# A change to a kernel

A Trainium2 kernel in raw Bass. Each change is traced through the code before it is run; then its result is given, and at the end why.

## The inputs

From the reference program:

~~~python
D_MODEL = 1024
BATCH = 1
SEQ = 1024
DEPTH = 2
DEC_BATCH = 8
DEC_SEQ = 8
PAST_LEN = 1024
PAGE_SIZE = 128
N_SB_LAYERS = (DEPTH + 1) // 2
N_RET_LAYERS = DEPTH // 2
H_A = 8
HD_A = 64
W_A = H_A * HD_A
SB_BIAS_INIT = -6.0
H_B = 4
DK_B = 128
DV_B = 128
F_B = H_B * DK_B
W_B = H_B * DV_B
H_C = 4
DK_C = 256
DV_C = 512
QK_C = H_C * DK_C
W_C = H_C * DV_C
W_EVEN_IN = 4 * W_A + 2 * F_B + 2 * W_B
W_EVEN_MIX = W_A + W_B
W_ODD_IN = 2 * QK_C + 2 * W_C
SPLITS_EVEN = (W_A, 2 * W_A, 3 * W_A, 4 * W_A, 4 * W_A + F_B, 4 * W_A + 2 * F_B, 4 * W_A + 2 * F_B + W_B)
SPLITS_ODD = (QK_C, 2 * QK_C, 2 * QK_C + W_C)
Q_BLOCK = 128
HGRN_CHUNK = 64
RET_CHUNK = 128
ROPE_BASE = 10000.0
NORM_EPS = 1e-6
kernel_name = 'stickbreak_hgrn2_retention_decoder_step'
_drawn_inputs = setup_inputs
def setup_inputs(seed: int = 0) -> dict:
    key = jax.random.key(seed)
    ks = jax.random.split(key, 17)
    f32 = jnp.float32
    n_pages = PAST_LEN // PAGE_SIZE
    n_used = DEC_BATCH * n_pages
    n_pool = (5 * n_used + 3) // 4
    nrm = jax.random.normal
    x_prompt = nrm(ks[0], (BATCH, SEQ, D_MODEL), f32)
    x_sample = nrm(ks[1], (DEC_BATCH, DEC_SEQ, D_MODEL), f32)
    cache_k = nrm(ks[2], (N_SB_LAYERS, n_pool, PAGE_SIZE, H_A, HD_A), f32)
    cache_v = nrm(ks[3], (N_SB_LAYERS, n_pool, PAGE_SIZE, H_A, HD_A), f32)
    page_table = jax.random.permutation(ks[4], n_pool)[:n_used].reshape(DEC_BATCH, n_pages).astype(jnp.int32)
    state_hgrn = 0.5 * nrm(ks[5], (N_SB_LAYERS, DEC_BATCH, H_B, DK_B, DV_B), f32)
    state_ret = 0.5 * nrm(ks[6], (N_RET_LAYERS, DEC_BATCH, H_C, DK_C, DV_C), f32)
    norm_g = 1.0 + 0.1 * nrm(ks[7], (DEPTH, D_MODEL), f32)
    w_in_even = nrm(ks[8], (N_SB_LAYERS, D_MODEL, W_EVEN_IN), f32) * D_MODEL ** -0.5
    w_out_even = nrm(ks[9], (N_SB_LAYERS, W_EVEN_MIX, D_MODEL), f32) * W_EVEN_MIX ** -0.5
    q_norm_g = 1.0 + 0.1 * nrm(ks[10], (N_SB_LAYERS, HD_A), f32)
    k_norm_g = 1.0 + 0.1 * nrm(ks[11], (N_SB_LAYERS, HD_A), f32)
    sb_logit_bias = SB_BIAS_INIT + 0.1 * nrm(ks[16], (N_SB_LAYERS, H_A), f32)
    hgrn_lower_bounds = 0.5 * nrm(ks[12], (N_SB_LAYERS + 1, F_B), f32)
    hgrn_out_norm_g = 1.0 + 0.1 * nrm(ks[13], (N_SB_LAYERS, DV_B), f32)
    w_in_odd = nrm(ks[14], (N_RET_LAYERS, D_MODEL, W_ODD_IN), f32) * D_MODEL ** -0.5
    w_out_odd = nrm(ks[15], (N_RET_LAYERS, W_C, D_MODEL), f32) * W_C ** -0.5
    return {'x_prompt': x_prompt, 'x_sample': x_sample, 'cache_k': cache_k, 'cache_v': cache_v,
            'page_table': page_table, 'state_hgrn': state_hgrn, 'state_ret': state_ret,
            'norm_g': norm_g, 'w_in_even': w_in_even, 'w_out_even': w_out_even,
            'q_norm_g': q_norm_g, 'k_norm_g': k_norm_g, 'sb_logit_bias': sb_logit_bias,
            'hgrn_lower_bounds': hgrn_lower_bounds,
            'hgrn_out_norm_g': hgrn_out_norm_g, 'w_in_odd': w_in_odd, 'w_out_odd': w_out_odd}
def setup_inputs(seed=0):
    import zlib
    import numpy as np
    out = dict(_drawn_inputs(seed))
    spreads = {}
    factors = {'q_norm_g': 64.0, 'sb_logit_bias': 64.0, 'cache_k': 8.0, 'cache_v': 8.0}
    for name, (base, spread) in spreads.items():
        noise = np.random.default_rng([zlib.crc32(name.encode()), seed]).standard_normal(out[name].shape)
        drawn = base * np.exp(spread * noise) if base else spread * noise
        out[name] = __import__('jax').numpy.asarray(drawn.astype(out[name].dtype))
    for name, factor in factors.items():
        out[name] = (out[name] * factor).astype(out[name].dtype)
    return out
~~~

## The kernel

This version passes the check below. Parts that the changes do not touch are left out, as marked.

~~~python
from contextlib import ExitStack, contextmanager
from dataclasses import dataclass
import numpy as np
import concourse.bass as bass
from concourse import mybir
F32 = mybir.dt.float32
F32R = mybir.dt.float32r
I32 = mybir.dt.int32
ACT = mybir.ActivationFunctionType
ALU = mybir.AluOpType
AX_X = mybir.AxisListType.X
P = 128
D = 1024
KD = D // P
TP = 1024
NS, LS = 8, 8
TS = NS * LS
T = TP + TS
NT = TP // P + 1
HA, DA = 8, 64
WA = HA * DA
HB, DB = 4, 128
WB = HB * DB
HC, DK, DV = 4, 256, 512
WC = HC * DV
# ... lines 26 to 32 left out
WBLK = 256
# ... lines 34 to 44 left out
def by_head(x):
    full = x.rearrange("f t -> (f t)")
    nr = x.shape[0] // (HC * P)
    prompt = full[0:x.shape[0] * TP].rearrange("(h p c r t) -> h p c r t", p=P, h=HC, r=nr, t=P)
    sample = full[x.shape[0] * TP:].rearrange("(p h r t) -> h p r t", p=P, h=HC, r=nr)
    return prompt, sample
def rows_of(t):
    return P if t < NT - 1 else TS
UNITS = {"norm": NT, "copy": NT, "silu_tm": NT, "silu": 12, "plain": 12, "rotary": 12}
# ... lines 54 to 56 left out
NBANK = 6
NSTAGE = 3
NX = 4
_held = {}
@dataclass
class OutFirst:
    mix_fm: object
# ... lines 64 to 70 stand in the diff
        even = tag == "even"
        out = None if even else OutFirst(*_held.pop("out0"))
        bank = [ctx.enter_context(nc.psum_tensor(f"{tag}_bank{i}", [P, 512], F32)) for i in range(NBANK)]
        turn = [ctx.enter_context(nc.psum_tensor(f"{tag}_turn{i}", [P, 4, P], F32)) for i in range(2)]
# ... lines 75 to 81 stand in the diff
        rstd = sb("rstd", [P, NT])
        gain = sb("gain", [P, KD])
        ident = sb("ident", [P, P])
        eps = sb("eps", [P, 1])
        raw = sb("raw", [P, 2, KD // 2, WBLK])
        w_hi = sb("w_hi", [P, NSLOT, KD, WBLK], F32R)
        w_lo = sb("w_lo", [P, NSLOT, KD, WBLK], F32R)
        if even:
            stage_tm = sb("stage_tm", [P, NSTAGE, 2 * WBLK])
        if even:
            stage_fm = sb("stage_fm", [P, 2, T])
            negative = _held["negative"] = nc.dram_tensor("sig_neg_fm", (WB, T), F32).ap()
            square = sb("square", [P, D])
            lower = square[0:TS, 0:2 * WBLK]
            qk_gain = sb("qk_gain", [P, 2, DA])
            head_sq = sb("head_sq", [P, 2, 2 * WBLK])
            head_ss = sb("head_ss", [P, 2, HA])
            head_std = sb("head_std", [P, 2, HA])
# ... lines 100 to 108 stand in the diff
            stage_tm = shared[:, 0:ntm].rearrange("p (s n) -> p s n", s=NSTAGE)
            rot = shared[:, ntm:ntm + nrot].rearrange("p (s n) -> p s n", s=4)
            mix = shared[:, 0:2 * KD * P].rearrange("p (s c n) -> p s c n", s=2, c=KD)
# ... lines 112 to 118 stand in the diff
            even_hi, even_split, odd_hi, odd_split = sem("even_hi"), sem("even_split"), sem("odd_hi"), sem("odd_split")
            m_hi_done, m_split = sem("m_hi"), sem("m_split")
            o_full, added, summed, chunk_used, table_in = sem("o_full"), sem("added"), sem("summed"), sem("chunk_used"), sem("table_in")
            mix_cols = out.mix_fm.rearrange("(c p) t -> p c t", p=P)
            ow_rows = out.weight.rearrange("(c p) n -> p c n", p=P)
        const_in = sem("const_in")
        x_load = [sem(f"x_load{i}") for i in range(nx)]
        sumsq_done, std_done, rstd_done, diag_done = sem("sumsq"), sem("std"), sem("rstd"), sem("diag")
        turned, hi_done, lo_done = sem("turned"), sem("hi"), sem("lo")
        raw_in = [sem("raw0"), sem("raw1")]
        w_hi_done, w_split, w_used = sem("w_hi"), sem("w_split"), sem("w_used")
        w_at_hand = sem("w_at_hand")
# ... lines 131 to 137 stand in the diff
            sem("hsq"), sem("hss"), sem("hstd"), sem("hrstd"), sem("hn"))
        NBLK = 2 * sum(n for _, n, _ in segments)
        NCONST = 16 * (4 if even else 2)
        w_rows = weight.rearrange("(c p) n -> p c n", p=P)
        block = ctx.enter_context(nc.Block())
        def starts():
            at = dict(pair=0, unit=0, tm=0, fm=0, norm=0, staged=0)
            for kind, n, place in segments:
                yield kind, n, place, dict(at)
# ... lines 147 to 165 left out
        def _(sp):
# ... lines 167 to 171 left out
            if even:
# ... lines 173 to 175 left out
                for t in range(NT):
                    if t >= nx:
                        sp.wait_ge(turned, 2 * (t - nx + 1))
                    sp.dma_start(x_in[0:rows_of(t), t % nx, :], x_of(t)).then_inc(x_load[t % nx], 16)
# ... lines 180 to 184 left out
            else:
# ... lines 186 to 190 left out
                for c in range(KD):
                    if c >= NRAW:
                        sp.wait_ge(*split_by(c - NRAW))
                    sp.dma_start(oraw[:, c % NRAW, :], ow_rows[:, c, :]).then_inc(oraw_in[c % NRAW], 16)
                    if c < 2:
                        load_mix(c)
                    if c == 2:
                        load_consts()
                for t in range(2, NT):
# ... lines 200 to 207 stand in the diff
            with sp.Fori(2, NBLK) as b:
                for half in range(2):
# ... lines 210 to 215 stand in the diff
                for half in range(2):
                    r = raw[:, half, :, :]
                    hi = w_hi[:, slot, half * 4:half * 4 + 4, :]
# ... lines 219 to 224 left out
            def load_residual(t):
                if t >= 2:
                    pool.wait_ge(y_left[t % 2], 16 * (t // 2))
                    pool.wait_ge(turned, 2 * (t - 2) + 2)
                pool.dma_start(x_in[0:rows_of(t), t % 2, :], out.x_of(t)).then_inc(res_in[t % 2], 16)
# ... lines 230 to 254 left out
        def _(pe):
# ... lines 256 to 279 left out
            def unit(kind, at, it, sub, u):
                pe.wait_ge(free, it * UNITS[kind] + (at["unit"] + u + 1))
                of = bank[(at["unit"] + sub * UNITS[kind] + u) % NBANK]
# ... lines 283 to 388 left out
        def _(act):
# ... lines 390 to 399 left out
            def act_unit(kind, place, at, it, sub, u):
                j = u % 6
                r = rows_of(u) if kind in BY_TOKEN else P
                src = bank[(at["unit"] + sub * UNITS[kind] + u) % NBANK]
# ... lines 404 to 522 left out
            for kind, n, place, at in starts():
                with two_by_two(act, n) as pairs:
                    for it, sub in pairs:
                        for u in range(UNITS[kind]):
# ... lines 527 to 533 stand in the diff
            if not even:
                act.wait_ge(y_left[0], 16 * (NT // 2 + 1))
                act.wait_ge(y_left[1], 16 * (NT // 2))
        @block.vector
        def _(dve):
            nc.vector.memset(eps[:], EPS).then_inc(eps_set, 1)
            dve.sem_inc(head_ss_done, 2)
            dve.sem_inc(staged, 1)
            dve.sem_inc(folded, 1)
            def gain_and_split(t):
                r = rows_of(t)
                for k in range(2):
# ... lines 546 to 550 left out
                    if t == NT - 1:
                        lo = slice(t * P, T)
                        dve.wait_ge(lo_done, 2 * t + 2 * k + 1)
                        dve.tensor_copy(h_hi[:, 4 * k:4 * k + 4, T:T + TS], h_lo[:, 4 * k:4 * k + 4, lo].bitcast(F32)).then_inc(lo_done, 1)
            heads = lambda x: x.rearrange("p (h d) -> p h d", d=DA)
            def dve_unit(kind, at, it, sub, u, norm_segments):
                s, j = divmod(u, 6)
                r = rows_of(u) if kind in BY_TOKEN else P
                src = bank[(at["unit"] + sub * UNITS[kind] + u) % NBANK]
# ... lines 560 to 676 left out
class Pages:
    def __init__(self, nc, ctx, cache_k, cache_v, page_table):
        sb = lambda n, s, d=F32: ctx.enter_context(nc.sbuf_tensor(n, s, d))
        self.NU = 2 * NPAGE
        self.table = sb("page_table", [1, NS * NPAGE], I32)
        self.k = [sb(f"k_page{i}", [P, self.NU, WA]) for i in range(2)]
        self.v = [sb(f"v_page{i}", [P, self.NU, WA]) for i in range(2)]
        self.table_in = nc.alloc_semaphore("table_in")
        self.k_in = [[nc.alloc_semaphore(f"k_in{i}{g}") for g in range(NPAGE)] for i in range(2)]
        self.v_in = [nc.alloc_semaphore(f"v_in{i}") for i in range(2)]
        self.page_table = page_table
        self.cache_k, self.cache_v = (c.rearrange("g t h d -> g t (h d)") for c in (cache_k, cache_v))
# ... lines 689 to 691 left out
    def load(self, sp, step, keys):
        i = step % 2
        cache, dst = (self.cache_k, self.k[i]) if keys else (self.cache_v, self.v[i])
        for u in range(self.NU):
            entry = (2 * step + u % 2) * NPAGE + u // 2
            page = sp.value_load(self.table[0:1, entry:entry + 1], min_val=0, max_val=cache.shape[0] - 1)
            sp.dma_start(dst[:, u, :], cache[bass.ds(page, 1)].rearrange("a t n -> (a t) n")).then_inc(
                self.k_in[i][u // 2] if keys else self.v_in[i], 16)
class FirstHead:
    NM = 7
    def __init__(self, nc, ctx, q_fm, sig_fm, neg_fm, bounds, masks):
        sb = lambda n, s, d=F32: ctx.enter_context(nc.sbuf_tensor(f"first_{n}", s, d))
        sem = lambda n: nc.alloc_semaphore(f"first_{n}")
        self.place = sb("place", [P, 6 * 8 * P])
        self.f, self.k, self.q, self.qd, self.e = (self.place[:, i * T:(i + 1) * T] for i in range(5))
        self.mask = sb("mask", [P, 6, 32], I32)
        self.ab, self.diff, self.half = sb("ab", [P, 2, HB]), sb("diff", [P, 2, HB]), sb("half", [P, 2, HB])
        self.lb, self.om = self.half[:, 0, :], self.half[:, 1, :]
        self.ab_in, self.f_in, self.k_in, self.q_in, self.mask_in = (sem(n) for n in ("ab_in", "f_in", "k_in", "q_in", "mask_in"))
        self.prep, self.f_done, self.k_done, self.qd_done, self.e_done = sem("prep"), sem("f"), sem("k"), sem("qd"), sem("e")
        self.of = q_fm, sig_fm, neg_fm, bounds, masks
    def load(self, sp):
        q_fm, sig_fm, neg_fm, bounds, masks = self.of
        sp.dma_start(self.ab[:], bounds.rearrange("e (h k) -> k e h", k=P), allow_slow_non_contiguous=True).then_inc(self.ab_in, 16)
        sp.dma_start(self.f, sig_fm[0:P, :]).then_inc(self.f_in, 16)
        sp.dma_start(self.k, neg_fm[0:P, :]).then_inc(self.k_in, 16)
        sp.dma_start(self.q, q_fm[0:P, :]).then_inc(self.q_in, 16)
        for g in range(4):
            sp.dma_start(self.mask[32 * g:32 * g + 32, :, :], masks[0:32, 2:8, 0:32]).then_inc(self.mask_in, 16)
    def gates(self, nc, h, f, k):
        nc.scalar.activation(f, f, ACT.Identity, scale=self.om[:, h:h + 1], bias=self.lb[:, h:h + 1]).then_inc(self.f_done, 1)
        nc.scalar.activation(k, k, ACT.Copy, scale=self.om[:, h:h + 1]).then_inc(self.k_done, 1)
    def blocks(self, f, e, j):
        at, n = 0, T
# ... lines 726 to 744 left out
def attend_prompt(nc, q_tm, k_tm, v_tm, gate_fm, bias_dram, mix_fm, consts, pages, first):
    with nc.cleanup_on_exit(), ExitStack() as ctx:
        sb = lambda n, s, d=F32: ctx.enter_context(nc.sbuf_tensor(f"ap_{n}", s, d))
        sem = lambda n: nc.alloc_semaphore(f"ap_{n}")
        NQ = 512
# ... lines 750 to 753 left out
        ident, tri, mask = sb("ident", [P, P]), sb("tri", [P, P]), sb("mask", [P, P])
        at, spot = 0, []
# ... lines 756 to 758 left out
        qk_in = spot[0].rearrange("p (a c n) -> p a c n", a=2, c=8)
        v_in, v = spot[1].rearrange("p (c n) -> p c n", c=8), sb("v", [P, 8, P])
# ... lines 761 to 770 left out
        steps = [(e, half, kb, lo) for half, kb, lo in head_steps for e in range(2)]
# ... lines 772 to 775 left out
        run = [2 * (1 - half) + e for e, half, _, _ in steps]
        const_in = sem("const_in")
        qk_load, v_load, gate_load = sem("qk_load"), sem("v_load"), sem("gate_load")
        turned, turn_hi, turn_read = sem("turned"), sem("turn_hi"), sem("turn_read")
# ... lines 780 to 978 left out
def attend_samples(nc, q_tm, k_tm, v_tm, gate_fm, bias_dram, mix_fm, consts, pages, first):
    with nc.cleanup_on_exit(), ExitStack() as ctx:
        sb = lambda n, s, d=F32: ctx.enter_context(nc.sbuf_tensor(f"as_{n}", s, d))
        sem = lambda n: nc.alloc_semaphore(f"as_{n}")
        ps = lambda n, s: ctx.enter_context(nc.psum_tensor(f"as_{n}", s, F32))
# ... lines 984 to 991 left out
        ident, ones = sb("ident", [P, P]), sb("ones", [P, P])
# ... lines 993 to 995 left out
        qk_in = spot[0:TS, :, :]
# ... lines 997 to 999 left out
        k_page, v_page, k_in, v_in = pages.k, pages.v, pages.k_in, pages.v_in
# ... lines 1001 to 1008 left out
        first_in, const_in = sem("first_in"), sem("const_in")
# ... lines 1010 to 1012 left out
        turned = sem("turned")
# ... lines 1014 to 1020 left out
        NFIRST, NCONST = 16 * 5, 16 * 5
# ... lines 1022 to 1047 left out
        def _(pool):
# ... lines 1049 to 1052 left out
            with pool.Fori(0, NTURN) as it:
                for i in range(2):
                    pool.wait_ge(new_logits, 2 * it + 1)
                    for s in range(2):
                        for e in range(2):
                            rows = slice(DA * e, DA * e + DA)
                            at = e * 2 * LS + s
                            dst = q_now[i][rows, :, s, at:at + 2 * LS - 1:2]
# ... lines 1061 to 1286 left out
        first = FirstHead(nc, ctx, q_fm, sig_fm, neg_fm, bounds, consts["level_mask"])
        attend_now(nc, first, *_held.pop("attend"))
        hgrn_now(nc, first, q_fm, sig_fm, neg_fm, v_tm, gate_fm, out_gain, state_in, state_prompt, state_samples, mix_fm, consts)
def hgrn_now(nc, first, q_fm, sig_fm, neg_fm, v_tm, gate_fm, out_gain, state_in, state_prompt, state_samples, mix_fm, consts):
    with nc.cleanup_on_exit(), ExitStack() as ctx:
        sb = lambda n, s, d=F32: ctx.enter_context(nc.sbuf_tensor(f"hg_{n}", s, d))
        two = lambda n, s: [sb(f"{n}{i}", s) for i in range(2)]
        four = lambda n, s: [sb(f"{n}{h}", s) for h in range(HB)]
        sem = lambda n: nc.alloc_semaphore(f"hg_{n}")
        ps = lambda n, s: ctx.enter_context(nc.psum_tensor(f"hg_{n}", s, F32))
        NM, NCH, NG = first.NM, TP // P, 2
# ... lines 1298 to 1303 left out
        ident, ones = sb("ident", [P, P]), sb("ones", [P, P])
# ... lines 1305 to 1307 left out
        f, k, q, qd, e = (rest_of(n, x) for n, x in (("f", first.f), ("k", first.k), ("q", first.q), ("qd", first.qd), ("e", first.e)))
        v, gate, s0 = four("v", [P, NT, P]), four("gate", [P, T]), four("s0", [P, NS, P])
# ... lines 1310 to 1316 left out
        on, mix = sb("on", [P, 4 * P]), sb("mix", [P, T])
        const_in, eps_set, cleared, zeroed = sem("const_in"), sem("eps_set"), sem("cleared"), sem("zeroed")
        sig_in, neg_in = ([None] + [sem(f"{n}{h}") for h in range(1, HB)] for n in ("sig_in", "neg_in"))
        q_in = [first.q_in] + [sem(f"q_in{h}") for h in range(1, HB)]
        v_in, gate_in, s0_in = ([sem(f"{n}{h}") for h in range(HB)] for n in ("v_in", "g_in", "s_in"))
# ... lines 1322 to 1324 left out
        turned, held, updates, updates_s, state_done = sem("turned"), sem("held"), sem("updates"), sem("updates_s"), sem("state")
# ... lines 1326 to 1330 left out
        NCONST = 16 * 4
        order = [(h, s - APART * h) for s in range(APART * (HB - 1) + NLEV) for h in range(HB) if 0 <= s - APART * h < NLEV]
# ... lines 1333 to 1418 left out
        def _(act):
# ... lines 1420 to 1434 left out
            def squares(h, g):
                src, _, tok = outputs_of(g)
# ... lines 1437 to 1481 left out
        def _(dve):
# ... lines 1483 to 1506 left out
            def finish(h, g):
                src, _, tok = outputs_of(g)
# ... lines 1509 to 1556 left out
        def _(pe):
# ... lines 1558 to 1594 left out
            def rest(h):
# ... lines 1596 to 1645 left out
                pe.wait_ge(s0_in[h], 16)
                out = outputs_of(NG)[0]
                pe.matmul(out, v[h][0:TS, NT - 1, :], scores_s[h % 2][:], start=True, stop=True)
                for c in range(NS):
                    mm = pe.matmul(out[:, c * LS:c * LS + LS], s0[h][:, c, :], qd[h][:, TP + c * LS:TP + c * LS + LS],
                                   start=False, stop=True, skip_group_check=True)
                mm.then_inc(o_done, 1)
                yield
                sums(h, NG)
            run(level, rest)
# ... lines 1656 to 1666 stand in the diff
        ps = lambda n, s: ctx.enter_context(nc.psum_tensor(f"rt_{n}", s, F32))
        NCH, J, R = TP // P, DK // P, DV // P
# ... lines 1669 to 1675 stand in the diff
        o = [ps("o0", [P, DV]), ps("o1", [P, DV])]
        u = [ps("u0", [P, DV]), ps("u1", [P, DV])]
        tr = ps("tr", [P, R, P])
        yp = [ps("y0", [P, 512]), ps("y1", [P, 512])]
# ... lines 1680 to 1699 stand in the diff
        m_hi, m_lo = sb("m_hi", [P, 2, R, P], F32R), sb("m_lo", [P, 2, R, P], F32R)
        ms = sb("ms", [P, R, 2 * TS], F32R)
        raw = sb("raw", [P, R, D])
        w_hi, w_lo = sb("w_hi", [P, R, D], F32R), sb("w_lo", [P, R, D], F32R)
        y = sb("y", [P, NT, D])
        y_r, raw_r = y[:].bitcast(F32R), raw[:].bitcast(F32R)
        vs_hi, vs_lo = (raw_r[0:TS, r:r + 2, :].rearrange("t a n -> t (a n)").rearrange("t (h n) -> t h n", h=HC) for r in (0, 2))
# ... lines 1707 to 1716 stand in the diff
        table_s_in = sem("table_s_in")
        eps_set, picked, first_qd = sem("eps_set"), sem("picked"), sem("first_qd")
        scm_done, scm_rounded, scm_split = sem("scm"), sem("scm_rounded"), sem("scm_split")
        kt_done, kd_rounded, kd_split = sem("kt"), sem("kd_rounded"), sem("kd_split")
        v_rounded, v_split, qd_done = sem("v_rounded"), sem("v_split"), sem("qd")
        o_done, u_done, us_done = sem("o"), sem("u"), sem("us")
        sq_done, ln_done, rs_done, gated, state_done, s1_done = (sem(n) for n in ("sq", "ln", "rs", "gated", "state", "s1"))
        tr_done, m_rounded, m_split = sem("tr"), sem("m_rounded"), sem("m_split")
        w_rounded, w_split_d, w_split_p, w_used = sem("w_rounded"), sem("w_split_d"), sem("w_split_p"), sem("w_used")
        full, added, summed = sem("full"), sem("added"), sem("summed")
        s1_left = [sem(f"s1_left{i}") for i in range(2)]
        state_left, y_left = sem("state_left"), sem("y_left")
        block = ctx.enter_context(nc.Block())
# ... lines 1730 to 1736 stand in the diff
            if n % SEQS == 2:
                units.append(("samples", n // SEQS))
        unit_of = {x: m for m, x in enumerate(units)}
        outs = [(n // NCH, t) for n in range(NSTEP) for t in ((6, NT - 1) if n % NCH == 6 else (n % NCH,))]
        out_of = {x: i for i, x in enumerate(outs)}
        def turned_in(n):
            if n == 0:
                return []
            more = [unit_of["samples", (n - 1) // SEQS]] if (n - 1) % SEQS == 2 else []
# ... lines 1746 to 1762 left out
        def _(sp):
            def load_qk(n):
                h, c = divmod(n, NCH)
                for dst, src in ((q, q_cols), (k, k_cols)):
                    sp.dma_start(dst[:, n % NQ], src[h, :, c]).then_inc(qk_in[n % NQ], 16)
            def load_v(n):
                h, c = divmod(n, NCH)
                sp.dma_start(v[:, n % NV], v_rows[c * P:c * P + P, h]).then_inc(v_in[n % NV], 16)
            def load_g(n):
                h, c = divmod(n, NCH)
# ... lines 1773 to 1779 stand in the diff
                    sp.dma_start(g_s[s * ROWS:(s + 1) * ROWS, grp, :], g_rows[at:at + ROWS, h]).then_inc(gs_in[grp], 16)
            def load_raw(h):
                for r in range(R):
# ... lines 1783 to 1804 stand in the diff
            load_y(1)
            load_gs(0, 1)
            for n in range(NSTEP):
                h, c = divmod(n, NCH)
                if n + NQ < NSTEP:
                    sp.wait_ge(kt_done, n + 1)
                    sp.wait_ge(qd_done, qd_until(n))
                    load_qk(n + NQ)
                if n + NV < NSTEP:
# ... lines 1814 to 1819 stand in the diff
                    sp.dma_start(state_prompt[h].rearrange("(j k) v -> k j v", k=P), state[:]).then_inc(state_left, 16)
                sp.wait_ge(s1_done, J * (n + 1))
                sp.dma_start(state_samples[c, h].rearrange("(j k) v -> k j v", k=P), s1[n % 2][:]).then_inc(s1_left[n % 2], 16)
                if n % SEQS >= 2 and n + 2 < NSTEP:
                    sp.wait_ge(o_done, unit_of["samples", n // SEQS] + 1)
                    for x in (n + 2, n + 3, n + 4) if n % SEQS == 2 else (n + 4,):
                        load_s0(x)
# ... lines 1827 to 1831 left out
                if n == NCH - 1:
                    for seq in range(NS):
                        sp.wait_ge(stacked[seq], NSTACK)
                        sp.wait_ge(stacked_k[seq], NSTACK)
                    load_y(NT - 1)
# ... lines 1837 to 1842 stand in the diff
                    sp.wait_ge(w_split_p, R // 2 * (h + 1))
                    load_raw(h + 1)
            for h, t in outs[-NT:]:
                sp.wait_ge(added, 2 * out_of[h, t] + 2)
                sp.dma_start(y_of(t), y[0:rows_of(t), t, :]).then_inc(y_left, 16)
            sp.wait_ge(state_left, 16 * HC)
            for i in range(2):
                sp.wait_ge(s1_left[i], 16 * NSTEP // 2)
            sp.wait_ge(y_left, 16 * NT)
        @block.gpsimd
        def _(pool):
# ... lines 1854 to 1857 left out
            def stack_keys(seq):
                rows, grp = slice(seq * LS, seq * LS + LS), seq // SEQS
                for part, ks in enumerate((ks_hi, ks_hi, ks_lo)):
                    pool.dma_start(k_stack[stack_rows(seq, part), grp].bitcast(F32), ks[rows].bitcast(F32)).then_inc(stacked_k[seq], 16)
            for n in range(NSTEP):
                h, c = divmod(n, NCH)
                if c:
                    pool.wait_ge(qk_in[n % NQ], 32 * (n // NQ) + 32)
                    if n >= 2:
                        pool.wait_ge(o_done, unit_of["step", n - 2] + 1)
                    nc.gpsimd.tensor_tensor(qd[:, n % 2], q[:, n % NQ], q_dec[:, h].unsqueeze(1).to_broadcast([P, J, P]),
                                            ALU.mult).then_inc(qd_done, 1)
                pool.wait_ge(v_rounded, n + 1)
                nc.gpsimd.tensor_tensor(v_lo[:, n % 2], v[:, n % NV], v_hi[:, n % 2].bitcast(F32), ALU.subtract).then_inc(v_split, 1)
                if n == 0:
                    pool.wait_ge(first_ks_hi, HC)
# ... lines 1874 to 1882 stand in the diff
                elif n < NS:
                    stack_keys(n)
# ... lines 1885 to 1889 left out
        def _(pe):
            kt_s = lambda h: yp[h // 2][0:TS, h % 2 * DK:(h % 2 + 1) * DK].rearrange("t (j n) -> t j n", j=J)
# ... lines 1892 to 1895 left out
            def scores(n):
                pe.wait_ge(qk_in[n % NQ], 32 * (n // NQ) + 32)
                if n:
                    pe.wait_ge(kd_split, n)
# ... lines 1900 to 1906 stand in the diff
                if m:
                    pe.wait_ge(m_split, m)
# ... lines 1909 to 1915 stand in the diff
            def sample_outputs(h, grp):
                m = unit_of["samples", h * NGRP + grp]
                pe.wait_ge(gated, m - 1)
                for s in range(SEQS):
                    pe.wait_ge(s0_in[s], 16 * (h * NGRP + grp + 1))
                rows, out = slice(grp * ROWS, (grp + 1) * ROWS), o[m % 2]
                for s in range(SEQS):
                    pe.matmul(out[s * ROWS:(s + 1) * ROWS, :], scm_s[rows, h, rows], v_s[rows, h], start=True, stop=False,
# ... lines 1924 to 1929 left out
            def product_out(h, t):
# ... lines 1931 to 1938 left out
                for half in range(2):
# ... lines 1940 to 1942 left out
                    else:
                        pe.wait_ge(first_ks, HC)
# ... lines 1945 to 1953 left out
            pe.wait_ge(table_in, NTABLE)
            scores(0)
            pe.wait_ge(smp_qk, 32)
            for h in range(HC):
                for j in range(J):
                    mm = pe.matmul(u[0][0:TS, h * TS:(h + 1) * TS], k_s[:, h, j], q_s[:, h, j], start=(h == 0 and j == 0), stop=(j == J - 1),
                                   skip_group_check=True)
# ... lines 1961 to 1967 stand in the diff
                h, c = divmod(n, NCH)
                i, m = n % 2, unit_of["step", n]
# ... lines 1970 to 1998 left out
                if n < NCH:
                    pe.wait_ge(stacked[n], NSTACK)
                    pe.wait_ge(stacked_k[n], NSTACK)
                grp, rows = c // SEQS, slice(c % SEQS * ROWS, c % SEQS * ROWS + 3 * LS)
                for j in range(J):
                    pe.wait_ge(state_done, J * n + j + 1)
                    pe.matmul(u[j][:], k_stack[rows, grp, h, j], v_stack[rows, grp, h], start=True, stop=True,
                              tile_position=(c % SEQS * ROWS, 0)).then_inc(us_done, 1)
                for x in outs_in(n):
                    product_out(*x)
                for x in samples_before:
                    pe.wait_ge(picked, SEQS)
# ... lines 2011 to 2017 left out
        def _(act):
            flat = lambda x: x.rearrange("p a b -> p (a b)")
# ... lines 2020 to 2030 stand in the diff
                act.wait_ge(v_in[n % NV], 16 * (n // NV) + 16)
                if n >= 2:
                    act.wait_ge(u_done, J * (n - 1))
                nc.scalar.copy(v_hi[:, n % 2], v[:, n % NV]).then_inc(v_rounded, 1)
                act.wait_ge(scm_done, n + 1)
                nc.scalar.activation(kd_hi[:, n % 2], kt, ACT.Copy, scale=k_dec[:, h:h + 1]).then_inc(kd_rounded, 1)
                nc.scalar.copy(scm_hi[:, n % 2], scm[:, n % 2]).then_inc(scm_rounded, 1)
            def norm(m):
# ... lines 2039 to 2044 left out
                nc.scalar.activation(ss[:, at], ss[:, at], ACT.Ln, scale=1.0 / DV, bias=eps[:]).then_inc(ln_done, 1)
                act.wait_ge(ln_done, m + 1)
                nc.scalar.activation(rs[:, at], ss[:, at], ACT.Exp, scale=-0.5).then_inc(rs_done, 1)
            def round_mix(m):
# ... lines 2049 to 2053 left out
                hi, _, src = parts_of(m)
# ... lines 2055 to 2072 left out
            for h in range(HC):
                act.wait_ge(first_kt, HC)
                src = yp[h // 2][0:TS, h % 2 * DK:(h % 2 + 1) * DK].rearrange("t (j n) -> t j n", j=J)
# ... lines 2076 to 2099 left out
        def _(dve):
# ... lines 2101 to 2122 left out
            def split_mix(m):
                hi, lo, src = parts_of(m)
# ... lines 2125 to 2148 left out
            for h in range(HC):
                src = yp[h // 2][0:TS, h % 2 * DK:(h % 2 + 1) * DK].rearrange("t (j n) -> t j n", j=J)
# ... lines 2151 to 2206 left out
def shape_tables():
# ... lines 2208 to 2233 left out
    decay = np.stack([np.where(rel >= 0, np.exp(np.maximum(rel, 0) * g), 0) for g in lg], 1)
# ... lines 2235 to 2238 left out
    flat = lambda x: x.reshape(x.shape[0], -1)
# ... lines 2240 to 2244 left out
def build(nc, a, o, consts):
# ... lines 2246 to 2250 left out
    k_p, v_p, k_s, v_s = (tm2(o[n]) for n in ("k_prompt", "v_prompt", "k_sample", "v_sample"))
# ... lines 2252 to 2260 left out
    x_of = lambda t: x_p[t * P:t * P + P] if t < NT - 1 else x_s
# ... lines 2262 to 2275 left out
    def head_fm(x, first=0):
# ... lines 2277 to 2285 left out
def make(nc, arrays):
    a = {n: nc.dram_tensor(f"in_{n}", arrays[f"in_{n}"].shape, mybir.dt.from_np(arrays[f"in_{n}"].dtype),
                           kind="ExternalInput").ap() for n in INPUTS}
    consts = {n[6:]: nc.dram_tensor(n, v.shape, mybir.dt.from_np(v.dtype), kind="ExternalInput").ap()
# ... lines 2290 to 2304 left out
~~~

## The check

Each version is built for the chip and then run in the instruction-level simulator with its race detector on. The run must end, and the outputs must be finite and agree with the reference within bounds. A version can fail by a data race, a semaphore race, a deadlock, NaN or inf, wrong values, a read of memory that it has not written, or a refusal by the build. The simulator fills memory that was never written with NaN and refuses most reads of bytes that still belong to an earlier tile.

## Change 1, to the kernel above

~~~diff
--- before.py
+++ after.py
@@ -64,7 +64,52 @@
     weight: object
     x_of: object
     y_of: object
-def project_in(nc, tag, x_of, gain_dram, weight, segments, consts, qk_gain_dram=None):
+class Ahead:
+    N, NQ, NV, NS0 = 4 * T + 2 * T + 2 * D, 3, 3, 3
+    def __init__(self, nc, ctx, q_fm, k_fm, v_tm, state_in, tables):
+        sem = lambda n: nc.alloc_semaphore(f"ahead_{n}")
+        self.place = ctx.enter_context(nc.sbuf_tensor("ahead_place", [P, self.N], F32))
+        self.k_dec = ctx.enter_context(nc.sbuf_tensor("ahead_k_dec", [P, HC], F32))
+        self.table_in, self.q_dec_in = sem("table_in"), sem("q_dec_in")
+        self.qk_in, self.v_in = [sem(f"qk_in{i}") for i in range(self.NQ)], [sem(f"v_in{i}") for i in range(self.NV)]
+        self.s0_in = [sem(f"s0_in{i}") for i in range(NS // 2)]
+        self.left_tm = [sem(f"left_tm{i}") for i in range(NSTAGE)]
+        self.of = q_fm, k_fm, v_tm, state_in, tables
+    def at(self, first, n):
+        return self.place[:, first:first + n]
+    def in_projection(self):
+        stage_rot = self.at(0, 4 * T).rearrange("p (s a t) -> p s a t", s=2, a=2)
+        return stage_rot, self.at(4 * T, T), self.at(5 * T, T), self.at(6 * T, 2 * D).rearrange("p (s n) -> p s n", s=2)
+    def in_retention(self):
+        qk, v = DK // P * P, DV
+        steps = lambda x: x.rearrange("p (n j t) -> p n j t", n=self.NQ, t=P)
+        q, k = steps(self.at(0, 3 * qk)), steps(self.at(3 * qk, 3 * qk))
+        v = self.at(6 * qk, 3 * DV).rearrange("p (n v) -> p n v", n=self.NV)
+        per_head = lambda x: x.rearrange("p (h t) -> p h t", h=HC)
+        decay, q_dec = per_head(self.at(3072, 512)), per_head(self.at(3584, 512))
+        ident, scm = self.at(6400, P), self.at(4096, 2 * P).rearrange("p (i n) -> p i n", i=2)
+        s0 = [self.at(first, 2 * DV).rearrange("p (j v) -> p j v", v=DV) for first in (4352, 5376, 7552)]
+        qd = self.at(6528, 512).rearrange("p (i j t) -> p i j t", i=2, t=P)
+        qd_s = self.at(7040, 512).rearrange("p (h j t) -> p h j t", h=HC, t=TS)
+        return q, k, v, decay, q_dec, ident, scm, s0, qd, qd_s
+    def load(self, sp):
+        q_fm, k_fm, v_tm, state_in, tables = self.of
+        q, k, v, decay, q_dec, ident, _, s0, _, _ = self.in_retention()
+        flat = lambda x: x.rearrange("p a b -> p (a b)")
+        for dst, src in ((ident, tables[:, 0:P]), (flat(decay), tables[:, P:5 * P]), (self.k_dec[:], tables[:, 15 * P:])):
+            sp.dma_start(dst, src).then_inc(self.table_in, 16)
+        for n in range(3):
+            for dst, src in ((q, q_fm), (k, k_fm)):
+                sp.dma_start(dst[:, n], by_head(src)[0][0, :, n]).then_inc(self.qk_in[n], 16)
+            sp.dma_start(v[:, n], v_tm[n * P:n * P + P, 0:DV]).then_inc(self.v_in[n], 16)
+            sp.dma_start(s0[n], state_in[n, 0].rearrange("(j k) v -> k j v", k=P)).then_inc(self.s0_in[n], 16)
+        sp.dma_start(flat(q_dec), tables[:, 5 * P:9 * P]).then_inc(self.q_dec_in, 16)
+def project_in(nc, tag, *args):
+    if tag == "even":
+        project_in_now(nc, tag, None, *args)
+    else:
+        _held["odd"] = args
+def project_in_now(nc, tag, ahead, x_of, gain_dram, weight, segments, consts, qk_gain_dram=None):
     with nc.cleanup_on_exit(), ExitStack() as ctx:
         sb = lambda n, s, d=F32: ctx.enter_context(nc.sbuf_tensor(f"{tag}_{n}", s, d))
         sem = lambda n: nc.alloc_semaphore(f"{tag}_{n}")
@@ -75,7 +120,7 @@
         h_hi = sb("h_hi", [P, KD, T + TS], F32R)
         h_lo = sb("h_lo", [P, KD, T], F32R)
         nx = NX if even else 2
-        x_in = sb("x_in", [P, nx, D])
+        x_in = sb("x_in", [P, nx, D]) if even else ahead.in_projection()[3]
         diag = sb("diag", [P, 2, P])
         ssum = sb("ssum", [P, NT])
         std = sb("std", [P, NT])
@@ -100,9 +145,7 @@
             head_rstd = sb("head_rstd", [P, 2, HA])
             head_n = sb("head_n", [P, 2, 2 * WBLK])
         else:
-            stage_rot = sb("stage_rot", [P, 2, 2, T])
-            cos = sb("cos", [P, T])
-            sin = sb("sin", [P, T])
+            stage_rot, cos, sin, _ = ahead.in_projection()
             ntm, nrot = NSTAGE * 2 * WBLK, 4 * 364
             shared = sb("shared", [P, ntm + nrot])
             flat = lambda x: x.rearrange("p s c n -> p (s c n)").rearrange("p (c n) -> p c n", n=D)
@@ -112,7 +155,7 @@
             m_hi, m_lo = sb("m_hi", [P, 2, KD, P], F32R), sb("m_lo", [P, 2, KD, P], F32R)
             square, lower = stage_rot[:, 0, 0, 0:D], x_in[0:TS, 0, 0:2 * WBLK]
             ow_hi, ow_lo = flat(w_hi[:]), flat(w_lo[:])
-            oraw = stage_rot[:].rearrange("p s a t -> p (s a t)")[:, 0:KD // 2 * D].rearrange("p (c n) -> p c n", n=D)
+            oraw = ahead.at(0, KD // 2 * D).rearrange("p (c n) -> p c n", n=D)
             NRAW = KD // 2
             oraw_in = [sem(f"oraw{i}") for i in range(NRAW)]
             mix_in, res_in, y_left = ([sem(f"{n}{i}") for i in range(2)] for n in ("mix", "res", "y_left"))
@@ -131,7 +174,7 @@
         full, lowered, folded = sem("full"), sem("lowered"), sem("folded")
         free = sem("free")
         staged = sem("staged")
-        left_tm = [sem(f"left_tm{i}") for i in range(NSTAGE)]
+        left_tm = [sem(f"left_tm{i}") for i in range(NSTAGE)] if even else ahead.left_tm
         left_fm = [sem("left_fm0"), sem("left_fm1")]
         eps_set = sem("eps_set")
         head_sq_done, head_ss_done, head_std_done, head_rstd_done, head_n_done = (
@@ -200,8 +243,8 @@
                     load_mix(t)
                     if t in (3, 4):
                         load_raw(0, t - 3)
-                sp.dma_start(cos[:], consts["cos"]).then_inc(table_in, 16)
-                sp.dma_start(sin[:], consts["sin"]).then_inc(table_in, 16)
+                sp.dma_start(cos, consts["cos"]).then_inc(table_in, 16)
+                sp.dma_start(sin, consts["sin"]).then_inc(table_in, 16)
                 for half in range(2):
                     sp.wait_ge(w_split, half + 1)
                     load_raw(1, half)
@@ -210,6 +253,15 @@
                     sp.wait_ge(w_split, 2 * b + half - 1)
                     sp.dma_start(raw[:, half, :, :],
                                  w_rows[:, half * 4:half * 4 + 4, bass.ds(b * WBLK, WBLK)]).then_inc(raw_in[half], 16)
+            if not even:
+                for i in range(2):
+                    sp.wait_ge(left_fm[i], 48 * HC + 16)
+                    sp.wait_ge(y_left[i], 16 * (NT // 2 + 1 - i))
+                for i in range(NSTAGE):
+                    sp.wait_ge(left_tm[i], 32 * (WC // (2 * WBLK)) * NT // NSTAGE + 16)
+                sp.wait_ge(turned, 2 * NT)
+                sp.wait_ge(staged, 12 * HC + 1)
+                ahead.load(sp)
         @block.gpsimd
         def _(pool):
             def split_slot(turn_of_slots, slot):
@@ -527,7 +579,7 @@
                             act_unit(kind, place, at, it, sub, u)
             tm = sum(n * UNITS[k] for k, n, _ in segments if k in BY_TOKEN)
             fm = sum(n * {"silu": 4, "plain": 8, "rotary": 2}.get(k, 0) for k, n, _ in segments)
-            for i in range(NSTAGE):
+            for i in range(NSTAGE if even else 0):
                 act.wait_ge(left_tm[i], 32 * (tm // NSTAGE) + 16)
             for i in range(2):
                 act.wait_ge(left_fm[i], (16 if even else 48) * (fm // 2) + 16)
@@ -1656,11 +1708,15 @@
 def project_out(nc, tag, mix_fm, weight, x_of, y_of):
     if tag == "out0":
         _held["out0"] = (mix_fm, weight, x_of, y_of)
-    else:
-        retention_out(nc, *_held.pop("retention"), weight, x_of, y_of)
+        return
+    q_fm, k_fm, v_tm, _, state_in, _, _, _, consts = args = _held.pop("retention")
+    with nc.cleanup_on_exit(), ExitStack() as ctx:
+        ahead = Ahead(nc, ctx, q_fm, k_fm, v_tm, state_in, consts["ret_p"])
+        project_in_now(nc, "odd", ahead, *_held.pop("odd"))
+        retention_out(nc, ahead, *args, weight, x_of, y_of)
 def retention(nc, *args):
     _held["retention"] = args
-def retention_out(nc, q_fm, k_fm, v_tm, g_tm, state_in, state_prompt, state_samples, mix_fm, consts, weight, x_of, y_of):
+def retention_out(nc, ahead, q_fm, k_fm, v_tm, g_tm, state_in, state_prompt, state_samples, mix_fm, consts, weight, x_of, y_of):
     with nc.cleanup_on_exit(), ExitStack() as ctx:
         sb = lambda n, s, d=F32: ctx.enter_context(nc.sbuf_tensor(f"rt_{n}", s, d))
         sem = lambda n: nc.alloc_semaphore(f"rt_{n}")
@@ -1669,7 +1725,7 @@
         NGRP, SEQS = 2, NS // 2
         ROWS = SEQS * LS
         NSTEP = HC * NCH
-        NQ, NV = 3, 3
+        NQ, NV = ahead.NQ, ahead.NV
         gamma = [1.0 - 2.0 ** (-5 - h) for h in range(HC)]
         sckt = ps("sckt", [P, P + J * P])
         sc, kt = sckt[:, 0:P], sckt[:, P:P + J * P].rearrange("p (j n) -> p j n", j=J)
@@ -1680,20 +1736,18 @@
         table_s = sb("table_s", [TS, HC * TS + NS + HC])
         decay_s = table_s[:, 0:HC * TS].rearrange("t (h s) -> t h s", h=HC)
         k_dec_s = table_s[:, HC * TS + NS:]
-        ident, decay = sb("ident", [P, P]), sb("decay", [P, HC, P])
-        q_dec, q_dec_s, k_dec = sb("q_dec", [P, HC, P]), sb("q_dec_s", [P, HC, TS]), sb("k_dec", [P, HC])
+        q, k, v, decay, q_dec, ident, scm, s0, qd, qd_s = ahead.in_retention()
+        q_dec_s, k_dec = sb("q_dec_s", [P, HC, TS]), ahead.k_dec
         eps, pick = sb("eps", [P, 1]), sb("pick", [P, ROWS])
-        q, k = sb("q", [P, NQ, J, P]), sb("k", [P, NQ, J, P])
-        v, g = sb("v", [P, NV, DV]), sb("g", [P, NV, DV])
+        g = sb("g", [P, NV, DV])
         v_s, g_s = sb("v_s", [TS, HC, DV]), sb("g_s", [P, NGRP, DV])
         k_stack, v_stack = sb("k_stack", [P, NGRP, HC, J, P], F32R), sb("v_stack", [P, NGRP, HC, DV], F32R)
         v_hi, v_lo = sb("v_hi", [P, 2, DV], F32R), sb("v_lo", [P, 2, DV], F32R)
         scm_hi, scm_lo = sb("scm_hi", [P, 2, P], F32R), sb("scm_lo", [P, 2, P], F32R)
         kd_hi, kd_lo = sb("kd_hi", [P, 2, J, P], F32R), sb("kd_lo", [P, 2, J, P], F32R)
-        qd_s, scm_s = sb("qd_s", [P, HC, J, TS]), sb("scm_s", [TS, HC, TS])
-        scm, qd = sb("scm", [P, 2, P]), sb("qd", [P, 2, J, P])
+        scm_s = sb("scm_s", [TS, HC, TS])
         state = sb("state", [P, J, DV])
-        s0 = [sb(f"s0{i}", [P, J, DV]) for i in range(SEQS)]
+        s0 = s0 + [sb("s0", [P, J, DV])[:]]
         s1 = [sb(f"s1{i}", [P, J, DV]) for i in range(2)]
         ss, rs = sb("ss", [P, 2]), sb("rs", [P, 2])
         og = sb("og", [P, 2, DV])
@@ -1707,10 +1761,10 @@
         raw_of = lambda h: raw if h else y[:, 3:3 + R, :]
         ks_hi, ks_lo = (y_r[0:TS, t, :].rearrange("t (h j n) -> t h j n", h=HC, j=J) for t in (7, 8))
         q_s, k_s = (s1[1][:, j, :].rearrange("p (h j t) -> p h j t", h=HC, j=J) for j in range(2))
-        table_in, const_in, smp_qk, smp_v, stacked = sem("table_in"), sem("const_in"), sem("smp_qk"), sem("smp_v"), [sem(f"stacked{s}") for s in range(NS)]
+        table_in, const_in, smp_qk, smp_v, stacked = ahead.table_in, sem("const_in"), sem("smp_qk"), sem("smp_v"), [sem(f"stacked{s}") for s in range(NS)]
         stacked_k = [sem(f"stacked_k{s}") for s in range(NS)]
-        qk_in, v_in, g_in = ([sem(f"{n}{i}") for i in range(k)] for n, k in (("qk_in", NQ), ("v_in", NV), ("g_in", NV)))
-        s0_in, gs_in = [sem(f"s0_in{i}") for i in range(SEQS)], [sem(f"gs_in{i}") for i in range(NGRP)]
+        qk_in, v_in, g_in = ahead.qk_in, ahead.v_in, [sem(f"g_in{i}") for i in range(NV)]
+        s0_in, gs_in = ahead.s0_in, [sem(f"gs_in{i}") for i in range(NGRP)]
         raw_in, y_in = [sem(f"raw_in{i}") for i in range(R)], [sem(f"y_in{t}") for t in range(NT)]
         first_sc, first_scm, first_kt, first_ks_hi, first_ks, first_vs_hi, first_vs = (
             sem(f"first_{n}") for n in ("sc", "scm", "kt", "ks_hi", "ks", "vs_hi", "vs"))
@@ -1730,7 +1784,8 @@
         (q_cols, q_cols_s), (k_cols, k_cols_s) = by_head(q_fm), by_head(k_fm)
         v_rows, g_rows = (t.rearrange("t (h n) -> t h n", n=DV) for t in (v_tm, g_tm))
         w_rows = weight.rearrange("(c p) n -> p c n", p=P)
-        NTABLE, NCONST, NSTACK = 16 * 3, 16 * 2, 16 * 3
+        LEFT = 32 * (2 * WC // (2 * WBLK)) * NT // NSTAGE + 16
+        NTABLE, NSTACK = 16 * 3, 16 * 3
         units = []
         for n in range(NSTEP):
             units.append(("step", n))
@@ -1773,7 +1828,7 @@
                 sp.dma_start(g[:, n % NV], g_rows[c * P:c * P + P, h]).then_inc(g_in[n % NV], 16)
             def load_s0(n):
                 h, c = divmod(n, NCH)
-                sp.dma_start(s0[c % SEQS][:], state_in[c, h].rearrange("(j k) v -> k j v", k=P)).then_inc(s0_in[c % SEQS], 16)
+                sp.dma_start(s0[c % SEQS], state_in[c, h].rearrange("(j k) v -> k j v", k=P)).then_inc(s0_in[c % SEQS], 16)
             def load_gs(h, grp):
                 at = TP + grp * ROWS
                 for s in range(SEQS):
@@ -1783,22 +1838,13 @@
                     sp.dma_start(raw_of(h)[:, r, :], w_rows[:, h * R + r, :]).then_inc(raw_in[r], 16)
             def load_y(t):
                 sp.dma_start(y[0:rows_of(t), t, :], x_of(t)).then_inc(y_in[t], 16)
-            load_qk(0)
-            load_v(0)
             for dst, src in ((q_s, q_cols_s), (k_s, k_cols_s)):
                 sp.dma_start(dst, src.rearrange("h p j t -> p h j t")).then_inc(smp_qk, 16)
             sp.dma_start(v_s[:], v_rows[TP:T]).then_inc(smp_v, 16)
-            load_qk(1)
-            load_v(1)
             load_g(0)
-            load_s0(0)
-            load_qk(2)
-            load_v(2)
             load_g(1)
-            load_s0(1)
             load_raw(0)
             load_g(2)
-            load_s0(2)
             load_gs(0, 0)
             load_s0(3)
             load_y(0)
@@ -1814,6 +1860,9 @@
                     sp.wait_ge(v_split, n + 1)
                     load_v(n + NV)
                     sp.wait_ge(gated, unit_of["step", n] + 1)
+                    if n + NV == (HC - 1) * NCH:
+                        for x in ahead.left_tm:
+                            sp.wait_ge(x, LEFT)
                     load_g(n + NV)
                 if c == NCH - 1:
                     sp.wait_ge(state_done, J * (n + 1))
@@ -1837,6 +1886,9 @@
                     load_y(NT - 2)
                 if n % SEQS == 3 and h + 1 < HC:
                     sp.wait_ge(gated, unit_of["samples", n // SEQS] + 1)
+                    if h + 1 == HC - 1 and c < SEQS:
+                        for x in ahead.left_tm:
+                            sp.wait_ge(x, LEFT)
                     load_gs(h + 1, n // SEQS % NGRP)
                 if c == NCH - 1 and h + 1 < HC:
                     sp.wait_ge(w_split_d, R // 2 * (h + 1))
@@ -1874,9 +1926,10 @@
                     pool.wait_ge(first_ks, HC)
                     stack_keys(0)
                     pool.wait_ge(table_in, NTABLE)
-                    pool.wait_ge(const_in, NCONST)
+                    pool.wait_ge(const_in, 16)
+                    pool.wait_ge(ahead.q_dec_in, 16)
                     pool.wait_ge(smp_qk, 32)
-                    nc.gpsimd.tensor_tensor(qd_s[:], q_s, q_dec_s[:].unsqueeze(2).to_broadcast([P, HC, J, TS]), ALU.mult).then_inc(first_qd, 1)
+                    nc.gpsimd.tensor_tensor(qd_s, q_s, q_dec_s[:].unsqueeze(2).to_broadcast([P, HC, J, TS]), ALU.mult).then_inc(first_qd, 1)
                     for s in range(SEQS):
                         at = s * (ROWS + LS)
                         nc.gpsimd.tensor_copy(pick[:, s * LS:s * LS + LS], ident[:, at:at + LS]).then_inc(picked, 1)
@@ -1900,7 +1953,7 @@
                 for j in range(J):
                     pe.matmul(sc, k[:, n % NQ, j], q[:, n % NQ, j], start=(j == 0), stop=(j == J - 1))
                 for j in range(J):
-                    mm = pe.transpose(kt[:, j], k[:, n % NQ, j], ident[:])
+                    mm = pe.transpose(kt[:, j], k[:, n % NQ, j], ident)
                 mm.then_inc(kt_done, 1)
             def turn_out(m):
                 pe.wait_ge(gated, m + 1)
@@ -1909,7 +1962,7 @@
                 for r in range(R):
                     part = og[:, m % 2, r * P:r * P + P]
                     if units[m][0] == "step":
-                        mm = pe.transpose(tr[:, r, :], part, ident[:])
+                        mm = pe.transpose(tr[:, r, :], part, ident)
                     else:
                         mm = pe.matmul(tr[:, r, 0:ROWS], part, pick[:], start=(r == 0), stop=True, skip_group_check=True)
                 mm.then_inc(tr_done, 1)
@@ -1961,7 +2014,7 @@
             mm.then_inc(first_sc, 1)
             for h in range(HC):
                 for j in range(J):
-                    mm = pe.transpose(kt_s(h)[:, j], k_s[:, h, j], ident[:])
+                    mm = pe.transpose(kt_s(h)[:, j], k_s[:, h, j], ident)
                 mm.then_inc(first_kt, 1)
             scores(1)
             for n in range(NSTEP):
@@ -2020,11 +2073,8 @@
             tables = consts["ret_p"]
             widths = [P, HC * P, HC * P, HC * TS, NS * TS, HC]
             at = [sum(widths[:i]) for i in range(len(widths))]
-            for dst, i in ((ident[:], 0), (flat(decay[:]), 1), (k_dec[:], 5)):
-                act.dma_start(dst, tables[:, at[i]:at[i] + widths[i]]).then_inc(table_in, 16)
             act.dma_start(table_s[:], consts["ret_s"]).then_inc(table_s_in, 16)
-            for dst, i in ((flat(q_dec[:]), 2), (flat(q_dec_s[:]), 3)):
-                act.dma_start(dst, tables[:, at[i]:at[i] + widths[i]]).then_inc(const_in, 16)
+            act.dma_start(flat(q_dec_s[:]), tables[:, at[3]:at[3] + widths[3]]).then_inc(const_in, 16)
             load_exp_ln(nc)
             def prepare(n):
                 h, c = divmod(n, NCH)
~~~

### Trace

1. Hunks in diff order.
 - `Ahead`: one `ahead_place` [P, N], `ahead_k_dec`, semaphores for tables, q/k, v, s0 and `left_tm`, plus `load`.
 - `project_in` defers the odd call through `_held["odd"]`.
 - `x_in`, `stage_rot`, `cos`, `sin` and `oraw` become views of `place`; odd `left_tm` comes from `ahead`.
 - SP of the odd projection gets waits and `ahead.load(sp)` at its end.
 - ACT's closing `left_tm` loop runs `NSTAGE if even else 0` times.
 - `project_out` opens `Ahead`, then runs the projection and the retention.
 - Retention: q, k, v, decay, q_dec, ident, scm, three s0, qd and qd_s become views; the early loads go; `NCONST` goes; `LEFT` waits are added before two late g loads; `[:]` is dropped on views.

2. Extents of `place`. T = 1088, so N = 6*1088 + 2048 = 8576 floats. The projection uses stage_rot 0–4352, cos 4352–5440, sin 5440–6528 and x_in 6528–8576. Retention uses q 0–768, k 768–1536, v 1536–3072, decay 3072–3584, q_dec 3584–4096, scm 4096–4352, s0 4352–5376 and 5376–6400, ident 6400–6528, qd 6528–7040, qd_s 7040–7552, third s0 7552–8576. These tile exactly, with no overlap and no overrun. `oraw` needs 4*1024 = 4096 floats, inside stage_rot.

3. Does `ahead.load` overwrite projection data still in use? It fills 0–4096, 4352–6528 and 7552–8576. `left_fm[i] >= 48*4+16 = 208` equals the closing count that ACT uses: fm = 4 rotary * 2 = 8, and 48*(8//2)+16 = 208. So all stage_rot stores have landed. `staged >= 12*4+1 = 49` covers the 48 rotary units, with one added by `dve.sem_inc(staged, 1)`, so cos and sin have served their last unit, as far as printed. `turned >= 2*NT` covers the last x_in turn, and `y_left` at 80 and 64 matches ACT's counts. These reuses close.

4. Are the DRAM sources written? q and k close through `left_fm`. For v, `left_tm[i] >= 32*4*9//3+16 = 400`: v has 4 column groups of 512 by 9 tiles, 36 units, 12 per slot at 32 each, plus 16. This holds if v precedes g, as `SPLITS_ODD` has it; the segment list is not printed. Could a later store's increments meet the 400? A slot's next store should follow the landing of its previous one, because the slot is restaged first; those lines are left out. Nothing printed shows a false meeting.

5. Tables and counts in retention. `table_in` gets ident, decay and k_dec, 48 = `NTABLE`. q_dec has its own semaphore and pool waits `q_dec_in >= 16` and `const_in >= 16`; only q_dec_s remains on `const_in`. q_dec is first used at n = 1, after that n = 0 wait in pool's own stream. `qk_in[n]` gets 32 and `v_in[n]` 16, as the removed loads gave. s0 0–2 get 16 each and `load_s0(3)` stays. Counts agree.

6. SBUF space. Projection views removed: 17408 + 4352 + 4352 + 8192 = 34304 B, exactly `place`. Retention removals: ident 512, decay and q_dec 2048 each, k_dec 16, q and k 3072 each, v 6144, qd_s 2048, scm 1024, qd 2048, three s0 12288, which is 34320 B: `place` plus `k_dec`. Retention's own remaining tensors come to 177348 B. With 34320 that is 211668 of about 212,800 B, and a few dozen bytes of padding still fit. The total is unchanged from the passing kernel.

7. The removed ACT wait. tm = (4 + 4)*9 = 72 units, 24 per slot, so the old closing wait was `left_tm[i] >= 32*24+16 = 784`. The new SP wait asks only 400. Slot reuse makes ACT see store 23 of a slot land before it stages store 24, but the last store of each slot (g head 3, tiles 6, 7 and 8) can be in flight when the projection's block ends. The question splits in two: who reads the destination, and who rewrites the source.

8. Destination. LEFT = 32*8*9//3+16 = 784. SP waits for it at n = 19 (h = 2, c = 3) before `load_gs(3, 0)` and at n = 21, where n + 3 = 24, before the first head-3 g load. Heads 0–2 landed before their slots were reused. The DRAM read closes.

9. Source. `stage_tm` is a view of `shared`, an `odd_` tensor allocated in `project_in_now`'s own ExitStack, not in `Ahead`. It is released on exit while stores may still read it. Offsets from the end of `ahead`: h_hi 36864, h_lo to 71680, diag and small ones to 73360, raw to 81552. w_hi must hold the 8 chunks of 1024 that `ow_hi` indexes, and larger would not fit, so w_hi and w_lo take 32768 each, to 147088. `shared` starts at 147088; its three 2048 B slots end at 153232.

10. What retention puts there. In order: table_s 1072, q_dec_s to 2096, eps and pick to 2228, g to 8372, v_s 16564, g_s 20660, k_stack 28852, v_stack 45236, v_hi and v_lo 53428, scm parts 55476, kd parts 59572, scm_s 60596, state 64692, s0 68788, s1 76980, ss and rs 76996, og 81092, m parts 89284, ms 91332, raw 107716, w_hi 124100, w_lo 140484, y 140484–177348. With 4096 B per tile, y[1] starts at 144580, y[2] at 148676 and y[3] at 152772. Slot 0 lies over y[1] and y[2], slot 1 over y[2], slot 2 over y[2] and the first 460 B of y[3]. Small padding shifts both sides by about the same amount.

11. When are those bytes rewritten? `raw_of(0)` is `y[:, 3:7, :]`, so `load_raw(0)` writes y[3] near the start of retention's SP stream. `load_y(1)` follows, before the `for n in range(NSTEP)` loop. Both precede the first `LEFT` wait at n = 19. Could a block-end barrier order them? The Trainium skill says a DMA's landing is known only from its full completion count, and that DMAs on the same or different queues are not ordered. An engine barrier does not count the store's semaphore, and the code itself waits `LEFT` later because the stores are still open. What `cleanup_on_exit` does is not printed, but the removed wait was the printed line that held the block open.

12. Rank. A read of the last g stage slot by its store and a write of the same bytes by `load_raw(0)` or `load_y(1)` have no ordering wait. This is present on every schedule that the detector judges, ahead of any possible wrong g value. The new accesses of steps 3 to 5 and 8 closed. The forecast is a data race at the start of retention.

Verdict before the run: it fails with a data race (chance of passing: 21 in 100).

### Result

The version failed with a data race.

~~~text
RaceCondition: Single-core race (core 0)
WRITE(rt_y) without proper synchronization with prior op READ(odd_shared) that updates ahead_left_tm2 to 784, but this WRITE only waited on ahead_left_tm2 >= 752 since its last clear or decrement (112 increments before that are not counted). Both are SDMA packets (numbered per (queue, engine) ring, over the whole run, in the order their producers registered them): prior is packets on HWDGE queue of Activation (qActDynamicHW) engines 0,1,2,3,4,5,6,7,8,9,10,11,12,13,14,15 (#272 on engine 0); current is packets on HWDGE queue of SP (qSPDynamicHW) engines 0,1,2,3,4,5,6,7,8,9,10,11,12,13,14,15 (#35 [cut]
Prior Instruction I-13697 : ACT DMACopy out=[dt.float32@g1_tm_set:R[Activation_tmp_13695][[2048, 64], [1, 256]], R64[Activation_bcreg1_lo:Activation_bcreg1_hi]] in=[dt.float32@odd_shared_set+1280:[[2992, 64], [1, 256]], R64[Activation_bcreg1_lo:Activation_bcreg1_hi]] queue=qActDynamicHW mode=Copy oob_is_err=True cce_op=AluOpType.bypass single_packet=False ant_dge_precooked=False  update:S[ahead_left_tm2]+=16
Current Instruction I-14351 :  SP DMACopy out=[dt.float32@rt_y_set+3072:[[9216, 128], [1, 1024]]] in=[dt.float32@in_w_out_odd_set:[[1024, 128], [1, 1024]]] queue=qSPDynamicHW mode=Copy oob_is_err=True cce_op=AluOpType.bypass single_packet=False ant_dge_precooked=True  update:S[rt_raw_in0]+=16
~~~

## Trying a fix

Step 11 found it: `load_raw(0)` writes y[3] (`rt_y` +3072, `rt_raw_in0`) while the last slot-2 store still reads `odd_shared` +1280. Restaging ordered 752; the store ends at 784, which is `LEFT`. Waiting on all slots before `load_raw(0)` also covers `load_y(1)` and tile 2.

~~~diff
--- before.py
+++ after.py
@@ -1844,4 +1844,6 @@
             load_g(0)
             load_g(1)
+            for x in ahead.left_tm:
+                sp.wait_ge(x, LEFT)
             load_raw(0)
             load_g(2)
~~~

SP cannot write y[1], y[2] or y[3] until every slot's stores reach 784. Those stores were issued in the earlier block, so the wait should end; no bytes are added. Compute writes to these tiles likely follow SP's loads. The two later `LEFT` waits become redundant but harmless. A second fault could still show in left-out lines, such as a hidden count or another early write over freed projection memory; this risk looks modest. Chance of passing: 85 in 100.

The patched version passed the check.

The run confirms that the race is gone and that no second fault shows in the check; the patched version was not run on a chip. The patch cures the fault and keeps the early loads. It gives up the overlap of the last stores with `load_raw(0)` and the SP loads after it. The "tile 2" cover rests on left-out lines, which hold that tile's load. Both later `LEFT` waits could go.

## Why change 1 failed

The deciding rule comes from the Trainium skill's page "DMA: Bandwidth & Descriptors": the full completion count is what shows that a whole DMA is done, and nothing orders the 16 engines. Within one ring a later packet's write does come after an earlier packet's read, but here the store is on Activation's queue and the load on SP's, so no ring holds both. Before the change, ACT's closing `left_tm` loop waited for that count on every slot before the projection's ExitStack gave `shared` back. A chip could therefore store overwritten values into the last g rows; not run.

The trace in hindsight. The forecast was right, and for the right cause. Steps 7 and 9 to 11 decided it, and the recounted offsets hold.

Step 11 is too wide where it says that DMAs on the same queue are not ordered: a write after a read within one ring is ordered. The forecast does not need that part, since the two DMAs here are on different queues.

Step 12 is false in "the same bytes by `load_raw(0)` or `load_y(1)`" for the last slot: `y[1]` ends at 148676 and meets only slot 0 (147088 to 149136). Of these two calls only `load_raw(0)` hits slot 2, whose other bytes lie in `y[2]`.

Step 4's open doubt about slot reuse rested on left-out lines; the 752 in the message bears out, for slot 2, that a slot's earlier stores are waited for. The width of `w_hi` in step 9 and the part of `cleanup_on_exit` in step 11 were also inferred; the reported overlap and the missing ordering agree with both.

To carry over. When a wait for a staging buffer's outgoing stores moves past the end of the scope that owns the buffer, check the next writer of those SBUF bytes as well as the reader of the DRAM destination.
